# A change to a kernel

A Trainium2 kernel in raw Bass. Each change is traced through the code before it is run; then its result is given, and at the end why.

## The inputs

From the reference program:

~~~python
D_MODEL = 1024
BATCH = 1
SEQ = 256
DEPTH = 2
CHUNK = 64
Q_BLOCK = 128
EPS = 1e-6
A_HEADS = 4
A_QK_DIM = 32
A_V_DIM = 64
B_HEADS = 6
B_DIM = 64
CONV_WIDTH = 4
C_HEADS = 6
C_Q_LORA = 192
C_KV_LORA = 128
C_NOPE = 64
C_ROPE = 32
C_V_DIM = 64
ROPE_THETA = 10000.0
D_MIX = A_HEADS * A_V_DIM + B_HEADS * B_DIM + C_HEADS * C_V_DIM
IN_SIZES = (A_HEADS * A_QK_DIM, A_HEADS * A_QK_DIM, A_HEADS * A_QK_DIM, A_HEADS * A_QK_DIM, A_HEADS * A_V_DIM,
            B_HEADS * B_DIM, B_HEADS * B_DIM, B_HEADS * B_DIM, B_HEADS * B_DIM, B_HEADS, B_HEADS,
            C_Q_LORA, C_KV_LORA, C_ROPE)
IN_WIDTH = sum(IN_SIZES)
D_FF = 3584
N_EXPERTS = 8
TOP_K = 2
EXPERT_BLOCK = 256
kernel_name = "hybrid_hymba_diff_mlstm_mla_moe_block"
~~~

The reference program's inputs, by name, type and shape:

~~~text
x: float32 [1, 256, 1024]
c: float32 [1, 1024]
positions: int32 [1, 256]
w_ada: float32 [2, 2, 1024, 3072]
b_ada: float32 [2, 2, 3072]
g_norm: float32 [2, 4, 1024]
w_in: float32 [2, 1024, 2668]
w_out: float32 [2, 1024, 1024]
lam_q1: float32 [2, 32]
lam_k1: float32 [2, 32]
lam_q2: float32 [2, 32]
lam_k2: float32 [2, 32]
g_diff: float32 [2, 64]
w_conv: float32 [2, 4, 768]
b_conv: float32 [2, 768]
b_igate: float32 [2, 6]
b_fgate: float32 [2, 6]
g_mlstm: float32 [2, 384]
g_q_lat: float32 [2, 192]
g_kv_lat: float32 [2, 128]
w_uq: float32 [2, 192, 576]
w_ukv: float32 [2, 128, 768]
w_gate_d: float32 [1, 1024, 3584]
w_up_d: float32 [1, 1024, 3584]
w_down_d: float32 [1, 3584, 1024]
w_router: float32 [1, 1024, 8]
b_router: float32 [1, 8]
w_gate_e: float32 [1, 8, 1024, 3584]
w_up_e: float32 [1, 8, 1024, 3584]
w_down_e: float32 [1, 8, 3584, 1024]
~~~

## The kernel

This version passes the check below. Parts that the changes do not touch are left out, as marked.

~~~python
from contextlib import ExitStack
import numpy as np
import concourse.bass as bass
from concourse import mybir
F32 = mybir.dt.float32
F32R = mybir.dt.float32r
I32 = mybir.dt.int32
U32 = mybir.dt.uint32
ALU = mybir.AluOpType
ACT = mybir.ActivationFunctionType
AX = mybir.AxisListType
P = 128
T, D, L = 256, 1024, 2
TB = T // P
KD = D // P
CHUNK, EPS = 64, 1e-6
AH, AQ, AV = 4, 32, 64
BH, BD, CW = 6, 64, 4
CH, CQL, CKV, CN, CR, CV = 6, 192, 128, 64, 32, 64
FF, NE = 3584, 8
# ... lines 21 to 27 left out
SLOTS, SW = 7, 256
FT = FF // P
STAGES = FT // 2
EARLY = SLOTS - D // SW
USES = 3 * STAGES
# ... lines 33 to 35 left out
HI = 3
WIDE = 192
SLOTS_E = 2 * SLOTS
C_ID, C_TRI, C_CAUS, C_MU, C_MK, C_IOTA, C_ROT, C_FREQ, C_SEL, C_END = 0, 128, 256, 384, 512, 640, 1152, 1184, 1185, 1193
PAIRS = 2 * T
# ... lines 41 to 62 left out
def weight_uses():
# ... lines 64 to 79 left out
    for s in range(STAGES):
# ... lines 81 to 83 left out
        uses.append(("down", 0, s))
# ... lines 85 to 88 left out
def expert_uses():
    uses = []
    for s in range(STAGES):
        uses += [("gu", s, 0), ("gu", s, 1)]
        if s:
            uses.append(("down", s - 1))
    return uses + [("down", STAGES - 1)]
def pack_weights(inputs):
# ... lines 97 to 101 left out
    for kind, a, b in weight_uses():
# ... lines 103 to 108 left out
        elif kind == "down":
# ... lines 110 to 113 left out
def pack_experts(inputs):
    uses = expert_uses()
    out = np.empty((NE, len(uses), P, KD * SW), np.float32)
    tall = {k: inputs[f"w_{k}_e"][0].reshape(NE, KD, P, STAGES, SW) for k in ("gate", "up")}
    flat = inputs["w_down_e"][0].reshape(NE, STAGES, 2, P, D)
    for i, (kind, s, *half) in enumerate(uses):
        if kind == "down":
            out[:, i].reshape(NE, P, 2, D)[...] = flat[:, s].transpose(0, 2, 1, 3)
        else:
            for g, name in enumerate(("gate", "up")):
                k = slice(half[0] * KD // 2, (half[0] + 1) * KD // 2)
# ... lines 125 to 183 left out
def build(nc, ap, out, ypairs):
# ... lines 185 to 188 left out
    expert_at = {u: i for i, u in enumerate(expert_list)}
    assert len(expert_list) == USES and USES % SLOTS_E == 0
# ... lines 191 to 196 left out
    with ExitStack() as ctx:
        def sb(name, shape, dt=F32):
            return ctx.enter_context(nc.sbuf_tensor(name, shape, dt))
        def ps(name, shape):
            return ctx.enter_context(nc.psum_tensor(name, shape, F32))
        def sem(name):
            return ctx.enter_context(nc.semaphore(name))
# ... lines 204 to 211 left out
        with nc.sbuf_tensor("ring_parts", [P, SLOTS, KD * SW], F32R) as ring_parts:
# ... lines 213 to 216 left out
        with nc.sbuf_tensor("scr_parts", [P, KD * T], F32R) as scr_parts:
            pass
        scr = sb("scr", [P, KD, T])
        with nc.sbuf_tensor("h_parts", [P, 2, KD, T], F32R) as h_parts:
            pass
        tok = sb("tok", [P, TB, D])
        mixT = sb("mixT", [P, KD, T])
        con = sb("con", [P, C_END])
# ... lines 225 to 238 stand in the diff
        lam_in = sb("lam_in", [AQ, 4, L])
        lam_pr = sb("lam_pr", [AQ, 2, L])
        lam_e = sb("lam_e", [P, 2, L])
        lam_v = sb("lam_v", [P, L, 2])
# ... lines 243 to 263 left out
        with nc.sbuf_tensor("parts", [P, ARENA], F32R) as parts:
# ... lines 265 to 319 left out
        h_hi, h_lo = h_parts[:, 0, :, :], h_parts[:, 1, :, :]
# ... lines 321 to 324 left out
        sel = cut_parts("ffn", TB, PAIRS)
        cut("ffn", KD * SW - TB * PAIRS)
        w_hi_e = [scr_parts[:, :], parts[:, 0:KD * SW], cut_parts("ffn", KD * SW)]
        assert len(w_hi_e) == HI
        x_hi, x_lo = ([h_parts[:, i, :, j * P:(j + 1) * P] for j in range(TB)] for i in range(2))
# ... lines 330 to 334 left out
        xs = cut("ffn", KD * PAIRS + PAIRS)
# ... lines 336 to 345 left out
        zero8 = cut("route", NE)
        slot = cut("route", 2 * TB)
        msq = cut("route", TB)
        rstd = cut("route", TB)
# ... lines 350 to 356 stand in the diff
        y2 = tok
        ring_at = top["ffn"]
        ring_e = [ring[:, (n_before + i) % SLOTS, :, :] for i in range(SLOTS)] + [cut("ffn", KD, SW) for _ in range(SLOTS_E - SLOTS)]
        w_lo_e = [ring_parts[:, (n_before + i) % SLOTS, :] for i in range(SLOTS)]
        w_lo_e += [parts[:, ring_at + i * KD * SW:ring_at + (i + 1) * KD * SW] for i in range(SLOTS_E - SLOTS)]
# ... lines 362 to 366 left out
        iota = con[:, C_IOTA:C_IOTA + PAIRS]
# ... lines 368 to 382 left out
        params = [(prow[a:b, i, :], src) for i, rows_ in enumerate((rows1, rows2)) for a, b, src in rows_]
# ... lines 384 to 398 left out
        landed_e = [sem(f"landed_e{i}") for i in range(SLOTS_E)]
# ... lines 400 to 444 left out
        gu_full = sem("gu_full")
        silu_done = sem("silu_done")
        act_ready = sem("act_ready")
# ... lines 448 to 452 left out
        hlo_ready = sem("hlo_ready")
        table_ready = sem("table_ready")
        sel_ready = sem("sel_ready")
        xg_full = sem("xg_full")
# ... lines 457 to 462 stand in the diff
        end_full = sem("end_full")
        y1_scaled = sem("y1_scaled")
        y_summed = sem("y_summed")
        ysq_ready = sem("ysq_ready")
        msq_ready = sem("msq_ready")
        end_rstd = sem("end_rstd")
        conv_hi = sem("conv_hi")
        conv_lo = sem("conv_lo")
        x_split = sem("x_split")
        hi_used = sem("hi_used")
# ... lines 473 to 481 left out
        KINDS = ("gate", "up", "down")
        def dense_use(kind, s):
            return 3 * s + KINDS.index(kind)
        def split_free(d):
            s, kind = divmod(d - SPLITS, 3)
            return (down_done if kind == 2 else gu_full), 2 * s + 2
        def split_after(t):
            s = t // 2 + 1
            if s == STAGES:
                return []
            return [dense_use("down", s)] if t % 2 else [dense_use("gate", s), dense_use("up", s)]
# ... lines 493 to 496 left out
        def experts(eng, name, emit, first_variant=128):
# ... lines 498 to 504 left out
            with nc.body(label("next"), valid_engines=own):
                eng.reg_add(turn, turn, 1)
                eng.br_lt(turn, NE, on_true=label("pick"), on_false=label("done"))
# ... lines 508 to 524 left out
            nc.switch_bb(label("done"))
        def blocks(n):
            return [(j, min(P, n - j * P)) for j in range((n + P - 1) // P)]
        def gate_up_of(m, u):
            w = SW if m > 32 else P
            if m == P:
                return PG[:, u % 2, 0:w], PG[:, u % 2, w:2 * w], slice(0, P), w
            return PG[0:P // 2, u % 2, 0:w], PG[P // 2:P, u % 2, 0:w], slice(P // 2, P), w
# ... lines 533 to 537 left out
        def units(n):
            bl = blocks(n)
            return [(s * len(bl) + j, s, j, m) for s in range(STAGES) for j, m in bl]
# ... lines 541 to 546 left out
        def at_unit(e, n, u):
            return e * FT + (FT + (u + 1) * (2 // len(blocks(n))))
        def at_own(e, n, u):
            return e * FT + (u + 1) * (2 // len(blocks(n)))
        def turns(n):
            bl = [(j, m) for j, m in blocks(n)]
            return [(i, j, m) for i, (j, m) in enumerate(sorted(bl, key=lambda x: x[1]))]
# ... lines 554 to 563 left out
        def _(sp):
# ... lines 565 to 573 left out
            for u, (kind, a, b) in enumerate(uses):
                if u >= SLOTS:
                    sp.wait_ge(*last_reader(*uses[u - SLOTS]))
# ... lines 577 to 582 left out
                src = ap["weights"][0:1, at:at + P * n].rearrange("o (p c) -> p (o c)", p=P)
                if n < KD * SW:
                    src = src.rearrange("p (k c) -> p k c", k=KD)
                at += P * n
                sp.dma_start(slot, src).then_inc(landed[slot_of[u]], 16)
            def expert_use(i, e):
                slot = ring_e[i % SLOTS_E].rearrange("p k c -> p (k c)")
                src = ap["experts"][bass.ds(e * (USES * P) + i * P, P), :]
                sp.dma_start(slot, src).then_inc(landed_e[i % SLOTS_E], 16)
            def last_use(i, e):
                kind, s = expert_list[(i - SLOTS_E) % USES][0:2]
                return down_done if kind == "down" else gu_full, e * FT + ((FT if i >= SLOTS_E else 0) + 2 * s + 2)
            for i in range(EARLY):
                sp.wait_ge(*last_reader(*uses[n_before - SLOTS + i]))
                expert_use(i, 0)
            sp.wait_ge(y_full, 3)
            with sp.Fori(0, NE - 1) as e:
                for i in range(EARLY, USES):
                    sp.wait_ge(*last_use(i, e))
                    expert_use(i, e)
                for i in range(EARLY):
                    sp.wait_ge(*last_use(i, e + 1))
                    expert_use(i, e + 1)
# ... lines 606 to 611 stand in the diff
            sp.wait_ge(out_done, 16 * TB)
        @block.tensor
        def _(pe):
            mm = nc.tensor.matmul
# ... lines 616 to 633 left out
            def stats(kind, n, q):
# ... lines 635 to 645 left out
                for b in range(TB):
                    last = mm(bank[:, b:b + 1], s4[:, b * P:(b + 1) * P], ones[:, 0:1], start=True, stop=True)
# ... lines 648 to 651 left out
                for b in range(TB):
                    last = mm(bank[:, b * P:(b + 1) * P], ones[:, :], diag[:, b, :], start=True, stop=True)
# ... lines 654 to 679 left out
            def split_product(out_, w, x, c, first, last):
                c = slice(c, c + P)
# ... lines 682 to 696 left out
            def down_tile(t):
                d = dense_use("down", t // 2)
                pe.wait_ge(split_lo, d + 1)
                for k in range(KD):
                    last = split_product(Yk[:, k, :], d % SPLITS, (act_hi[:, t % 2, :], act_lo[:, t % 2, :]),
                                         t % 2 * D + k * P, t == 0 and k % 2 == 0, t == FT - 1)
                return last
            def mixer(l):
# ... lines 705 to 726 left out
                def a_unit(h, b):
# ... lines 728 to 730 left out
                    r = slice(AQ * h, AQ * (h + 1))
# ... lines 732 to 838 left out
                for i in range(4):
                    bank = take_sc((("rot", i), l))
                    src = qall[CN:CN + CR, 2 * i:2 * i + 2, :].rearrange("p h t -> p (h t)") if i < 3 else zT[CN:CN + CR, :]
                    n = 2 * T if i < 3 else T
                    mm(bank[CN:CN + CR, 0:n], rot, src, start=True, stop=True).then_inc(sc_full, 1)
# ... lines 844 to 888 left out
                for h in range(BH):
# ... lines 890 to 897 left out
                    r = slice(BD * (h % 2), BD * (h % 2) + BD)
# ... lines 899 to 944 left out
                for c in range(D // SW):
                    s = slot("out", c)
                    for j in range(2):
                        for k in range(KD):
                            last = mm(Yk[:, 2 * c + j, :], ring[:, s, k, j * P:(j + 1) * P], mixT[:, k, :],
# ... lines 950 to 974 left out
            for t in range(FT + 1):
                if t < FT:
                    if t >= 2:
                        pe.wait_ge(act_ready, t - 1)
                    gu_tile(t).then_inc(gu_full, 1)
                if t == 3:
                    ada_columns(ADA_DENSE)
                if t >= 1:
                    pe.wait_ge(act_ready, t)
# ... lines 984 to 1005 left out
            for b in range(TB):
                last = mm(bank[:, b * NE:(b + 1) * NE], s4[:, b * P:(b + 1) * P], strip_sum, start=True, stop=True)
# ... lines 1008 to 1020 left out
            for k in range(KD):
                f = slice(k * P, (k + 1) * P)
# ... lines 1023 to 1028 left out
            pe.sem_inc(ye_ready, 2)
            def landed_unit(e, *unit):
                i = expert_at[unit]
                pe.wait_ge(landed_e[i % SLOTS_E], e * (16 * USES // SLOTS_E) + 16 * (i // SLOTS_E + 1))
                return ring_e[i % SLOTS_E].rearrange("p k c -> p (k c)")
            def turn(e, n, u, m):
                pe.wait_ge(act_ready, at_unit(e, n, u))
# ... lines 1036 to 1039 left out
                    last = mm(tr[u % 2][:, f * P:(f + 1) * P], actK[r, u % 2, f * P:(f + 1) * P], ident[r, :],
                              start=True, stop=True)
                last.then_inc(tp_full, 2 // len(blocks(n)))
            def expert_whole(e, n):
                def gate_up(s):
# ... lines 1045 to 1050 stand in the diff
                        for i in range(P // n):
                            last = mm(bank[i * n:(i + 1) * n, 0:width], xe[:, k, 0:n],
                                      w[k // 4][:, k % 4, i * width:(i + 1) * width], start=(k == 0), stop=(k == KD - 1))
                    last.then_inc(gu_full, 2)
                def down(s):
                    w = landed_unit(e, "down", s).rearrange("p (f c) -> p f c", f=2)
                    pe.wait_ge(at_ready, at_own(e, n, s))
                    if s == 0:
                        pe.wait_ge(ye_ready, e * 2 + 2)
                    for f in range(2):
                        for o, c, width in outputs(0, n):
                            last = mm(o, actT[:, s % 2, f, 0:n], w[:, f, c:c + width],
                                      start=(s == 0 and f == 0), stop=(s == STAGES - 1 and f == 1))
                    last.then_inc(down_done, 2)
                for i in range(STAGES + 2):
                    if i < STAGES:
                        gate_up(i)
                    if 1 <= i <= STAGES:
# ... lines 1069 to 1085 stand in the diff
                        for k in range(KD // 2):
# ... lines 1087 to 1092 stand in the diff
                            last = mm(bank[:, 0:n], lo[:, k, i // 2, i % 2, :], h_parts[:, 0, h * KD // 2 + k, 0:n],
                                      start=False, stop=(h == 1 and k == KD // 2 - 1), skip_group_check=True)
                    if h == 1:
                        last.then_inc(gu_full, 2)
                def down_rest(s):
                    w = landed_unit(e, "down", s).rearrange("p (f c) -> p f c", f=2)
                    pe.wait_ge(act_ready, e * FT + FT + 2 * s + 2)
                    if s == 0:
                        pe.wait_ge(ye_ready, e * 2 + 2)
                    for f in range(2):
                        for o, c, width in outputs(1, n - P):
                            last = mm(o, wide_act[:, f, P:n], w[:, f, c:c + width],
                                      start=(s == 0 and f == 0), stop=(s == STAGES - 1 and f == 1))
                    last.then_inc(down_done, 1)
                def down_part(s, a, w, opens=False, closes=False):
                    w = w.rearrange("p (f c) -> p f c", f=2)
                    for f in range(2):
                        for o, c, width in outputs(0, P):
                            last = mm(o, a[:, s % 2, f, :], w[:, f, c:c + width],
                                      start=(opens and s == 0 and f == 0), stop=(closes and s == STAGES - 1 and f == 1))
                    return last
                def down(s):
                    q = expert_at["down", s]
                    hi_ready(e, q)
                    pe.wait_ge(at_ready, e * FT + 2 * s + 2)
                    down_part(s, at_hi, w_hi_e[q % HI], opens=True)
# ... lines 1119 to 1136 stand in the diff
                step = 2 // len(bl)
                def gate_up_part(s, h, x, w, opens=False, closes=False):
                    w = w.rearrange("p (k c) -> p k c", k=KD // 2)
                    for i, j, m in bl:
                        bank = PG[:, (s * len(bl) + i) % 2, :]
                        for k in range(KD // 2):
                            last = mm(bank, x[j][:, h * KD // 2 + k, :], w[:, k, :],
                                      start=(opens and k == 0), stop=(closes and k == KD // 2 - 1))
# ... lines 1145 to 1166 stand in the diff
                        u = s * len(bl) + i
                        for f in range(2):
                            for o, c, width in outputs(j, m):
                                last = mm(o, a[:, u % 2, f, :], w[:, f, c:c + width],
                                          start=(opens and s == 0 and f == 0), stop=(closes and s == STAGES - 1 and f == 1))
                        if closes:
                            last.then_inc(down_done, step)
                    return last
                def down(s):
                    q = expert_at["down", s]
                    if s == 0:
                        pe.wait_ge(ye_ready, e * 2 + 2)
                    hi_ready(e, q)
                    pe.wait_ge(at_ready, at_own(e, n, s * len(bl) + len(bl) - 1))
                    down_part(s, at_hi, w_hi_e[q % HI], opens=True)
                    down_part(s, at_lo, w_hi_e[q % HI]).then_inc(hi_used, 1)
                    lo_ready(e, q)
                    down_part(s, at_hi, w_lo_e[q % SLOTS_E], closes=True)
                for s in range(STAGES + 1):
                    if s < STAGES:
                        gate_up(s)
                    if s:
                        down(s - 1)
                    if s < STAGES:
                        for i, j, m in bl:
                            turn(e, n, s * len(bl) + i, m)
            def expert(e, n):
                pe.wait_ge(xe_ready, e + 1)
# ... lines 1195 to 1207 left out
        def _(act_e):
# ... lines 1209 to 1236 left out
            def mixer(l):
# ... lines 1238 to 1339 left out
                run(mixT[:, 0:2, :], bank.rearrange("p (a t) -> p a t", a=2), ACT.Copy, scale=gd[:, l:l + 1]).then_inc(free, 1)
                bank, free = tr_item("mt3")
                run(mixT[:, 6:8, :], bank.rearrange("p (a t) -> p a t", a=2), ACT.Copy).then_inc(free, 1)
            ae.dma_start(con[:, :], ap["consts"]).then_inc(x_in, 16)
            ae.dma_start(tok[:, :, :], ap["x"][0].rearrange("(b p) d -> p b d", p=P)).then_inc(x_in, 16)
            with nc.allow_non_contiguous_dma(reason="a few hundred single parameters, once"):
                for dst, src in params:
                    ae.dma_start(dst, src).then_inc(param_in, 16)
# ... lines 1348 to 1376 left out
            for i in range(2):
                k = slice(i * KD // 2, (i + 1) * KD // 2)
# ... lines 1379 to 1382 left out
            for t in range(FT):
                ae.wait_ge(gu_full, t + 1)
                if t >= 2:
                    ae.wait_ge(act_ready, t - 1)
# ... lines 1387 to 1391 left out
            squares_post(1, down_done, FT)
# ... lines 1393 to 1406 left out
            for k in range(0, KD, 2):
                ae.wait_ge(xg_full, k + 1)
                run(xs[:, k * PAIRS:(k + 1) * PAIRS], xg_banks[k], ACT.Copy).then_inc(xs_ready, 1)
            for b in range(TB):
                ae.sem_inc(y_stored[b], 16)
            ae.wait_ge(table_ready, 1)
            ae.wait_ge(xs_ready, KD)
            def silu(e, n, u, m):
                gate, up, r, width = gate_up_of(m, u)
                ae.wait_ge(gu_full, at_unit(e, n, u))
# ... lines 1417 to 1425 stand in the diff
            def turned_hi(e, n, u, m):
                ae.wait_ge(tp_full, at_own(e, n, u))
                if u >= 2:
                    ae.wait_ge(down_done, at_unit(e, n, u - 2))
                run(at_hi[:, u % 2, :, 0:m], turned_of(m, u), ACT.Copy).then_inc(athi_ready, 2 // len(blocks(n)))
# ... lines 1431 to 1437 stand in the diff
                def evict(s):
                    ae.wait_ge(gu_full, e * FT + FT + 2 * s + 2)
                    for i, pair in enumerate((PG, TRB)):
                        last = run(wide_lo[:, 2 * i:2 * i + 2, 0:n], pair[:, :, n:2 * n], ACT.Copy)
                    last.then_inc(low_copied, 1)
                    ae.wait_ge(act_ready, e * FT + FT + 2 * s + 1)
# ... lines 1444 to 1451 stand in the diff
                    elif s < STAGES - 1:
                        weights_hi(e, expert_at["gu", s + 1, 0])
                    evict(s)
                    if 0 < s < STAGES - 1:
                        weights_hi(e, expert_at["gu", s + 1, 1])
                    weights_hi(e, expert_at["down", s])
# ... lines 1458 to 1465 stand in the diff
                    while done < min(3 * s + 5, USES):
                        weights_hi(e, done)
                        done += 1
                    for i, j, m in bl:
                        turned_hi(e, n, s * len(bl) + i, m)
                    if done < USES:
                        weights_hi(e, done)
                        done += 1
# ... lines 1474 to 1479 stand in the diff
                for j, m in blocks(n):
                    for piece, c, width in outputs(j, m):
                        if c < D // 2:
                            last = run(yeK[0:m, j, c:c + width], piece, ACT.Copy)
                last.then_inc(ye_ready, 1)
                ae.wait_ge(ye_ready, e * 2 + 4)
                start = ae.value_load(first[0:1, bass.ds(e, 1)], min_val=0, max_val=PAIRS)
                for j, m in blocks(n):
# ... lines 1488 to 1493 stand in the diff
                run(y1[:, b, :], y1[:, b, :], ACT.Copy, scale=gt2[:, b, 0:1]).then_inc(y1_scaled, 1)
            for b in range(TB):
                ae.wait_ge(y_summed, b + 1)
                run(mixT[:, 4 * b:4 * b + 4, :].rearrange("p k t -> p (k t)"), y2[:, b, :], ACT.Square,
                    accum_out=msq[:, b:b + 1]).then_inc(ysq_ready, 1)
        @block.vector
        def _(ve):
# ... lines 1501 to 1515 left out
            def mean(kind, n):
                bank, free = tr_item(kind, n, "partial")
                V.tensor_copy(s4[:, :], bank[:, 0:T]).then_inc(free, 1)
# ... lines 1519 to 1521 left out
                for b in range(TB):
                    last = V.tensor_scalar(diag[:, b, :], ident, root_[:, b:b + 1], None, ALU.mult)
# ... lines 1524 to 1545 left out
            def ada(third):
# ... lines 1547 to 1551 left out
                m = slice(g * KD, (g + 1) * KD)
# ... lines 1553 to 1561 left out
            def mixer(l):
# ... lines 1563 to 1632 left out
                G = slice(0, BH)
                zero = scr[G, 7, :]
                mark(V.scalar_tensor_tensor(g_f[G, :], g_f[G, :], 0.0, g_e[G, :], ALU.min, ALU.subtract))
                settle()
                mark(V.tensor_tensor_scan(g_b[G, :], g_f[G, :], zero, 0.0, ALU.add, ALU.add))
                settle()
                mark(V.tensor_tensor(g_a[G, :], g_i[G, :], g_b[G, :], ALU.subtract))
                settle()
                mark(V.tensor_tensor_scan(g_m[G, :], g_a[G, :], zero, 0.0, ALU.max, ALU.max))
                settle()
                mark(V.scalar_tensor_tensor(g_b[G, :], g_b[G, :], -1.0, g_m[G, :], ALU.mult, ALU.subtract))
                settle()
                V.tensor_scalar(g_m[G, :], g_m[G, :], -1.0, None, ALU.mult).then_inc(gates_ready, 1)
# ... lines 1646 to 1748 left out
                V.tensor_copy(mixT[:, 5, :], bank[:, T:2 * T]).then_inc(free, 1)
# ... lines 1750 to 1787 left out
            for l in range(L):
                mark(V.tensor_tensor(lam_v[:, l, 1:2], lam_e[:, 1, l:l + 1], lam_e[:, 0, l:l + 1], ALU.subtract))
# ... lines 1790 to 1801 left out
            def split(d):
                ve.wait_ge(split_hi, d + 1)
                V.tensor_tensor(w_lo[d % SPLITS],
                                ring[:, slot_of[slot_of_dense(d)], :, :].rearrange("p k c -> p (k c)"),
                                w_hi[d % SPLITS].bitcast(F32), ALU.subtract).then_inc(split_lo, 1)
            for i in range(2):
                k = slice(i * KD // 2, (i + 1) * KD // 2)
                ve.wait_ge(h_hi_ready, i + 1)
                V.tensor_tensor(h_lo[:, k, :], hT[:, k, :], h_hi[:, k, :].bitcast(F32), ALU.subtract).then_inc(h_lo_ready, 1)
            for d in range(3):
                split(d)
            for t in range(FT):
# ... lines 1814 to 1820 left out
                V.tensor_tensor(act_lo[:, t % 2, :], act[:, t % 2, :], act_hi[:, t % 2, :].bitcast(F32),
                                ALU.subtract).then_inc(act_ready, 1)
# ... lines 1823 to 1832 left out
            V.tensor_copy(s4[:, :], bank[:, 0:T]).then_inc(free, 1)
# ... lines 1834 to 1843 left out
            V.tensor_tensor(gt2[:, :, 0:1], mx8[:, :, 1:2], mx8[:, :, 0:1], ALU.subtract).then_inc(gap_ready, 1)
# ... lines 1845 to 1852 left out
            for q in range(4):
                o = slice((q % 2) * 512, (q % 2 + 1) * 512)
                ve.wait_ge(htok_ready, q + 1)
                V.tensor_tensor(htok_lo[:, q // 2, o], Y[:, q, :], htok_hi[:, q // 2, o].bitcast(F32),
                                ALU.subtract).then_inc(hlo_ready, 1)
# ... lines 1858 to 1862 left out
            mark(V.tensor_tensor(upto, upto, total, ALU.subtract))
# ... lines 1864 to 1884 left out
            ve.sem_inc(table_ready, 1)
# ... lines 1886 to 1892 left out
            for k in range(1, KD, 2):
                ve.wait_ge(xg_full, k + 1)
                V.tensor_copy(xs[:, k * PAIRS:(k + 1) * PAIRS], xg_banks[k]).then_inc(xs_ready, 1)
            def gated(e, n, u, m):
                gate, up, r, width = gate_up_of(m, u)
                ve.wait_ge(silu_done, at_unit(e, n, u))
                V.tensor_tensor(actK[r, u % 2, 0:width], up, sgK[r, u % 2, 0:width],
                                ALU.mult).then_inc(act_ready, 2 // len(blocks(n)))
            def weights_lo(e, q):
                ve.wait_ge(conv_hi, e * USES + q + 1)
                V.tensor_tensor(w_lo_e[q % SLOTS_E], ring_e[q % SLOTS_E].rearrange("p k c -> p (k c)"),
                                w_hi_e[q % HI].bitcast(F32), ALU.subtract).then_inc(conv_lo, 1)
            def turned_lo(e, n, u, m):
# ... lines 1906 to 1908 left out
                V.tensor_tensor(at_lo[:, u % 2, :, 0:m], turned_of(m, u), at_hi[:, u % 2, :, 0:m].bitcast(F32),
                                ALU.subtract).then_inc(at_ready, 2 // len(blocks(n)))
            def turned_whole(e, n, u, m):
                ve.wait_ge(tp_full, at_own(e, n, u))
# ... lines 1913 to 1930 stand in the diff
                        ve.wait_ge(at_ready, e * FT + 2 * s)
                    for f, pair in enumerate((PG, TRB)):
                        last = V.tensor_tensor(wide_gu[:, f, :, 0:n], pair[:, :, 0:n], wide_lo[:, 2 * f:2 * f + 2, 0:n], ALU.add)
                    last.then_inc(act_ready, 1)
                    ve.wait_ge(silu_done, e * FT + FT + 2 * s + 2)
                    V.tensor_tensor(wide_act[:, :, 0:n], wide_act[:, :, 0:n], wide_gu[:, :, 0, 0:n],
                                    ALU.mult).then_inc(act_ready, 1)
                    ve.wait_ge(athi_ready, e * FT + 2 * s + 2)
                    V.tensor_tensor(at_lo[:, s % 2, :, :], wide_act[:, :, 0:P], at_hi[:, s % 2, :, :].bitcast(F32),
                                    ALU.subtract).then_inc(at_ready, 2)
                def down_lo(s):
                    ve.wait_ge(down_done, e * FT + FT + 2 * s + 1)
                    weights_lo(e, expert_at["down", s])
                for q in range(HI):
                    weights_lo(e, q)
                for s in range(STAGES):
                    if s == 0:
                        weights_lo(e, expert_at["gu", 1, 1])
                    else:
                        down_lo(s - 1)
                        if s < STAGES - 1:
                            weights_lo(e, expert_at["gu", s + 1, 0])
                    gated_wide(s)
                    if 0 < s < STAGES - 1:
                        weights_lo(e, expert_at["gu", s + 1, 1])
# ... lines 1956 to 1968 stand in the diff
                for s in range(STAGES):
                    for i, j, m in bl:
                        gated(e, n, s * len(bl) + i, m)
                    while done < min(3 * s + 5, USES):
                        weights_lo(e, done)
                        done += 1
                    for i, j, m in bl:
                        turned_lo(e, n, s * len(bl) + i, m)
                    if done < USES:
                        weights_lo(e, done)
# ... lines 1979 to 1984 stand in the diff
                for j, m in blocks(n):
                    for piece, c, width in outputs(j, m):
# ... lines 1987 to 1992 stand in the diff
            for b in range(TB):
                ve.wait_ge(y1_scaled, b + 1)
                ve.wait_ge(y_back[b], 32)
                V.scalar_tensor_tensor(y2[:, b, :], y2[:, b, :], gt2[:, b, 3:4], y1[:, b, :], ALU.mult,
# ... lines 1997 to 2013 left out
        def _(po):
            G = nc.gpsimd
            def roots(name, n):
                G.tensor_tensor(rs[:, MS[name], 0:n], ms[:, MS[name], 0:n], half[:, 0:n], ALU.pow).then_inc(rstd_ready, 1)
            def norm_roots(kind, n):
                po.wait_ge(*tr_done(kind, n, "total"))
                G.tensor_tensor(root_[:, :], meps[:, :], half[:, 0:TB], ALU.pow).then_inc(rstd_ready, 1)
            def update(n):
                for k in range(KD // 2):
                    po.wait_ge(upd_ready, KD * n + k + 1)
                    G.tensor_tensor(xT[:, k, :], xT[:, k, :], scr[:, k, :], ALU.add).then_inc(x_upd, 1)
            def mixer(l):
                for b in range(TB):
                    po.wait_ge(*pj_done(f"lat{b}", l))
                G.tensor_copy(latn[:, :, 320:352], lat[:, :, LATW - CR:LATW]).then_inc(kr_ready, 1)
                po.wait_ge(mean_ready, 3 * l + 1)
                po.wait_ge(kr_ready, l + 1)
                roots(("c", l), 4)
                R = slice(CN, CN + CR)
                cs = cos[R, :].rearrange("p (o t) -> p o t", o=1)
                po.wait_ge(*pj_done("uq1", l))
                po.wait_ge(*pj_done("uq2", l))
                po.wait_ge(rope_set, 2)
                po.wait_ge(rstd_ready, RS[("c", l)] + 1)
                G.tensor_tensor(qcos[R, 0:CH, :], qall[R, :, :], cs.to_broadcast([CR, CH, T]), ALU.mult).then_inc(qcos_ready, 1)
                G.tensor_tensor(qcos[R, CH, :], zT[R, :], cos[R, :], ALU.mult).then_inc(qcos_ready, 1)
                po.wait_ge(*sc_done("rot", 3, l))
                po.wait_ge(qcos_ready, 2 * (l + 1))
                G.tensor_copy(kall[R, :, :], kro[R, :].rearrange("p (o t) -> p o t", o=1).to_broadcast([CR, CH, T])).then_inc(rope_done, 1)
                po.wait_ge(obt_tanh, l + 1)
                po.wait_ge(rope_done, l + 1)
                G.tensor_scalar(obt, obt, 1.0, 0.5, ALU.add, ALU.mult).then_inc(obt_ready, 1)
                po.wait_ge(mean_ready, 3 * l + 2)
                roots(("a", l), 8)
                po.wait_ge(mean_ready, 3 * l + 3)
                roots(("b", l), 12)
            G.memset(ones[:, :], 1.0).then_inc(const_set, 1)
            G.memset(half[:, :], -0.5).then_inc(const_set, 1)
            G.memset(ccol[:, :, :], 0.0).then_inc(const_set, 1)
            G.memset(wr[:, :, NE:32], 0.0).then_inc(const_set, 1)
            po.wait_ge(const_set, 4)
# ... lines 2055 to 2063 left out
            po.wait_ge(y_full, 3)
            G.memset(xs[:, KD * PAIRS:], 0.0).then_inc(pad_zero, 1)
            po.wait_ge(pad_zero, 1)
            po.wait_ge(xs_ready, KD)
            po.wait_ge(table_ready, 1)
            with po.Fori(0, NE) as e:
# ... lines 2070 to 2076 stand in the diff
            for b in range(TB):
                po.wait_ge(y_stored[b], 16 * NE + 16)
            for b in range(TB):
                for c, to in enumerate((y1, y2)):
                    po.indirect_dma_start(to[:, b, :], None, ypairs[0:PAIRS, :],
                                          bass.IndirectOffsetOnAxis(row_of[:, 2 * b + c:2 * b + c + 1], 0)).then_inc(y_back[b], 16)
            for b in range(TB):
                po.wait_ge(msq_ready, b + 1)
                G.tensor_tensor(rstd[:, b:b + 1], msq[:, b:b + 1], half[:, 0:1], ALU.pow).then_inc(end_rstd, 1)
# ... lines 2086 to 2088 left out
def kernel(**inputs):
# ... lines 2090 to 2100 left out
    ypairs = nc.dram_tensor("ypairs", (PAIRS + T, D), F32, kind="Internal").ap()
# ... lines 2102 to 2104 left out
~~~

## The check

Each version is built for the chip and then run in the instruction-level simulator with its race detector on. The run must end, and the outputs must be finite and agree with the reference within bounds. A version can fail by a data race, a semaphore race, a deadlock, NaN or inf, wrong values, a read of memory that it has not written, or a refusal by the build. The simulator fills memory that was never written with NaN and refuses most reads of bytes that still belong to an earlier tile. The race detector takes semaphore waits and drains, with what follows from them, as order. Queue order serves between TensorE's matmuls and transposes, except in the row-tile case below; on another engine it does not order a compute instruction's write after an earlier compute instruction's read, whatever the distance. It also counts as data races, when nothing orders them, two engines on one PSUM bank and 32-partition quadrant, reads included; two matmuls from different row tiles of one tiling mode into one bank and quadrant; and two Pool instructions in which different Q7 cores both read or both write the same 16 partitions, the cores being counted from each operand's start partition. A wait on an engine's compute instruction covers its earlier compute instructions. Most reads of SBUF or PSUM bytes last written under another tensor's name are refused, padding included.

## Change 1, to the kernel above

~~~diff
--- before.py
+++ after.py
@@ -225,14 +225,15 @@
         ones = sb("ones", [P, P])
         pcol = sb("pcol", [P, 2, P])
         ccol = sb("ccol", [P, KD, 32])
-        s4 = sb("s4", [P, T])
+        strip = sb("strip", [P, 2 * T])
+        s4 = strip[:, 0:T]
         with nc.sbuf_tensor("arow_parts", [P, 2 * SW], F32R) as arow_parts:
             pass
         arow = sb("arow", [P, 2, SW])
         prow = arow[:, :, 0:P]
         meps = sb("meps", [P, TB])
         root_ = sb("root_", [P, TB])
-        diag = sb("diag", [P, TB, P])
+        diag = strip[:, T:2 * T].rearrange("p (b t) -> p b t", b=TB)
         mod = sb("mod", [P, 2 * L, 24])
         gs = sb("gs", [P, 2 * L, KD])
         gg = sb("gg", [P, 2 * L, KD])
@@ -350,7 +351,7 @@
         wide_lo = con[:, C_TRI:C_TRI + 4 * WIDE].rearrange("p (b t) -> p b t", b=4)
         wide_gu = shaped(rope[:, 0:4 * WIDE], 2, 2, WIDE)
         wide_act = wide_gu[:, :, 1, :]
-        xe = mixT
+        xe = strip[:, :].rearrange("p (k t) -> p k t", k=KD)
         yeK = hT.rearrange("p k t -> p (k t)").rearrange("p (b d) -> p b d", b=TB)
         htok_hi, htok_lo = (h_parts[:, i, :, :].rearrange("p k t -> p (k t)").rearrange("p (b d) -> p b d", b=TB) for i in range(2))
         y1 = scr.rearrange("p k t -> p (k t)").rearrange("p (b d) -> p b d", b=TB)
@@ -457,6 +458,8 @@
         xs_ready = sem("xs_ready")
         pad_zero = sem("pad_zero")
         xe_ready = sem("xe_ready")
+        xr_ready = sem("xr_ready")
+        x_rest = sem("x_rest")
         y_stored = [sem(f"y_stored{i}") for i in range(TB)]
         y_back = [sem(f"y_back{i}") for i in range(TB)]
         diag8_ready = sem("diag8_ready")
@@ -606,6 +609,9 @@
             for i in range(EARLY, USES):
                 sp.wait_ge(*last_use(i, NE - 1))
                 expert_use(i, NE - 1)
+            for i in range(HI):
+                sp.wait_ge(*last_use(i, NE))
+                sp.sem_inc(landed_e[i], 16)
             for b in range(TB):
                 sp.wait_ge(out_ready, b + 1)
                 sp.dma_start(out[0][b * P:(b + 1) * P, :], y1[:, b, :]).then_inc(out_done, 16)
@@ -1045,6 +1051,10 @@
                     w = [landed_unit(e, "gu", s, h).rearrange("p (k c) -> p k c", k=KD // 2) for h in range(2)]
                     if s >= 2:
                         pe.wait_ge(act_ready, at_unit(e, n, s - 2))
+                    if s < 2:
+                        hi_ready(e, s + 1)
+                    if s == 1:
+                        pe.sem_inc(hi_used, USES)
                     bank = PG[:, s % 2, :]
                     width = gate_up_of(n, s)[3]
                     for k in range(KD):
@@ -1069,17 +1079,15 @@
                         turn(e, n, i - 1, n)
                     if i >= 2:
                         down(i - 2)
-                pe.sem_inc(hi_used, USES)
             def hi_ready(e, q):
                 pe.wait_ge(conv_hi, e * USES + q + 1)
             def lo_ready(e, q):
                 pe.wait_ge(conv_lo, e * USES + q + 1)
             def expert_wide(e, n):
                 banks = [PG[:, 0, :], PG[:, 1, :], tr[0], tr[1]]
-                def gate_up_half(s, h):
+                def gate_up_high(s, h):
                     q = expert_at["gu", s, h]
                     hi = w_hi_e[q % HI].rearrange("p (k g f c) -> p k f g c", k=KD // 2, g=2, f=2)
-                    lo = w_lo_e[q % SLOTS_E].rearrange("p (k g f c) -> p k f g c", k=KD // 2, g=2, f=2)
                     hi_ready(e, q)
                     for i, bank in enumerate(banks):
                         both = bank[:, 0:2 * n].rearrange("p (v t) -> p v t", v=2)
@@ -1087,6 +1095,9 @@
                             last = mm(both, hi[:, k, i // 2, i % 2, :], h_parts[:, :, h * KD // 2 + k, 0:n],
                                       start=(h == 0 and k == 0), stop=False, skip_group_check=True)
                     last.then_inc(hi_used, 1)
+                def gate_up_low(s, h):
+                    q = expert_at["gu", s, h]
+                    lo = w_lo_e[q % SLOTS_E].rearrange("p (k g f c) -> p k f g c", k=KD // 2, g=2, f=2)
                     lo_ready(e, q)
                     for i, bank in enumerate(banks):
                         for k in range(KD // 2):
@@ -1119,18 +1130,21 @@
                     down_part(s, at_lo, w_hi_e[q % HI]).then_inc(hi_used, 1)
                     lo_ready(e, q)
                     down_part(s, at_hi, w_lo_e[q % SLOTS_E], closes=True).then_inc(down_done, 1)
-                pe.wait_ge(x_split, e * 4 + 4)
-                for s in range(STAGES + 1):
+                pe.wait_ge(x_split, e * 4 + 6)
+                gate_up_high(0, 0)
+                gate_up_high(0, 1)
+                gate_up_low(0, 0)
+                gate_up_low(0, 1)
+                for s in range(1, STAGES + 1):
                     if s < STAGES:
-                        if s:
-                            pe.wait_ge(act_ready, e * FT + FT + 2 * s - 1)
-                        gate_up_half(s, 0)
-                    if s:
-                        down_rest(s - 1)
+                        pe.wait_ge(act_ready, e * FT + FT + 2 * s - 1)
+                        gate_up_high(s, 0)
+                        gate_up_low(s, 0)
+                    down_rest(s - 1)
                     if s < STAGES:
-                        gate_up_half(s, 1)
-                    if s:
-                        down(s - 1)
+                        gate_up_high(s, 1)
+                        gate_up_low(s, 1)
+                    down(s - 1)
                 pe.sem_inc(tp_full, FT)
             def expert_split(e, n):
                 bl = turns(n)
@@ -1145,22 +1159,32 @@
                         if closes:
                             last.then_inc(gu_full, step)
                     return last
+                def gate_up_high(s, h):
+                    q = expert_at["gu", s, h]
+                    hi_ready(e, q)
+                    gate_up_part(s, h, x_hi, w_hi_e[q % HI], opens=(h == 0))
+                    gate_up_part(s, h, x_lo, w_hi_e[q % HI]).then_inc(hi_used, 1)
+                def gate_up_low(s, h):
+                    q = expert_at["gu", s, h]
+                    lo_ready(e, q)
+                    gate_up_part(s, h, x_hi, w_lo_e[q % SLOTS_E], closes=(h == 1))
                 def gate_up(s):
                     for i, j, m in bl:
                         u = s * len(bl) + i
                         if u >= 2:
                             pe.wait_ge(act_ready, at_unit(e, n, u - 2))
-                    for h in range(2):
-                        q = expert_at["gu", s, h]
-                        hi_ready(e, q)
-                        if s == 0 and h == 0:
-                            pe.wait_ge(x_split, e * 4 + 2)
-                        gate_up_part(s, h, x_hi, w_hi_e[q % HI], opens=(h == 0))
-                        if s == 0 and h == 0:
-                            pe.wait_ge(x_split, e * 4 + 4)
-                        gate_up_part(s, h, x_lo, w_hi_e[q % HI]).then_inc(hi_used, 1)
-                        lo_ready(e, q)
-                        gate_up_part(s, h, x_hi, w_lo_e[q % SLOTS_E], closes=(h == 1))
+                    if s == 0:
+                        pe.wait_ge(x_split, e * 4 + 6)
+                        if n > WIDE:
+                            pe.wait_ge(x_rest, e * 2 + 2)
+                        gate_up_high(s, 0)
+                        gate_up_high(s, 1)
+                        gate_up_low(s, 0)
+                    else:
+                        gate_up_high(s, 0)
+                        gate_up_low(s, 0)
+                        gate_up_high(s, 1)
+                    gate_up_low(s, 1)
                 def down_part(s, a, w, opens=False, closes=False):
                     w = w.rearrange("p (f c) -> p f c", f=2)
                     for i, j, m in bl:
@@ -1417,9 +1441,9 @@
                 if u >= 2:
                     ae.wait_ge(act_ready, at_unit(e, n, u - 2))
                 run(sgK[r, u % 2, 0:width], gate, ACT.Silu).then_inc(silu_done, 2 // len(blocks(n)))
-            def weights_hi(e, q):
+            def weights_hi(e, q, not_first=True):
                 ae.wait_ge(landed_e[q % SLOTS_E], e * (16 * USES // SLOTS_E) + 16 * (q // SLOTS_E + 1))
-                if q >= HI:
+                if q >= HI or not_first:
                     ae.wait_ge(hi_used, e * USES + (q - HI + 1))
                     ae.wait_ge(conv_lo, e * USES + (q - HI + 1))
                 run(w_hi_e[q % HI], ring_e[q % SLOTS_E].rearrange("p k c -> p (k c)"), ACT.Copy).then_inc(conv_hi, 1)
@@ -1431,7 +1455,7 @@
             def expert_whole(e, n):
                 for u, s, j, m in units(n):
                     silu(e, n, u, m)
-                ae.sem_inc(conv_hi, USES)
+                ae.sem_inc(conv_hi, USES - HI)
                 ae.sem_inc(athi_ready, FT)
                 ae.sem_inc(low_copied, STAGES)
             def expert_wide(e, n):
@@ -1444,8 +1468,6 @@
                     run(wide_gu[:, :, 0, 0:n], wide_gu[:, :, 0, 0:n], ACT.Silu).then_inc(silu_done, 2)
                     ae.wait_ge(act_ready, e * FT + FT + 2 * s + 2)
                     run(at_hi[:, s % 2, :, :], wide_act[:, :, 0:P], ACT.Copy).then_inc(athi_ready, 2)
-                for q in range(HI):
-                    weights_hi(e, q)
                 for s in range(STAGES):
                     if s == 0:
                         weights_hi(e, expert_at["gu", 1, 1])
@@ -1458,8 +1480,7 @@
             def expert_split(e, n):
                 bl = turns(n)
                 done = HI + 1
-                for q in range(done):
-                    weights_hi(e, q)
+                weights_hi(e, HI)
                 for s in range(STAGES):
                     for i, j, m in bl:
                         silu(e, n, s * len(bl) + i, m)
@@ -1474,6 +1495,8 @@
                 ae.sem_inc(low_copied, STAGES)
             def expert(e, n):
                 (expert_whole if n < P else expert_split if n % P == 0 else expert_wide)(e, n)
+                for q in range(HI):
+                    weights_hi(e + 1, q)
                 ae.wait_ge(down_done, e * FT + 2 * FT)
                 for b in range(TB):
                     ae.wait_ge(y_stored[b], e * 16 + 16)
@@ -1488,6 +1511,8 @@
                     ae.dma_start(ypairs[bass.ds(start + j * P, m), :], yeK[0:m, j, :]).then_inc(y_stored[j], 16)
                 if len(blocks(n)) == 1:
                     ae.sem_inc(y_stored[1], 16)
+            for q in range(HI):
+                weights_hi(0, q, not_first=False)
             experts(ae, "act", expert)
             for b in range(TB):
                 ae.wait_ge(y_back[b], 32)
@@ -1913,18 +1938,22 @@
                 if u >= 2:
                     ve.wait_ge(down_done, at_unit(e, n, u - 2))
                 V.tensor_copy(actT[:, u % 2, :, 0:m], turned_of(m, u)).then_inc(at_ready, 2 // len(blocks(n)))
+            def tokens_split(e):
+                ve.wait_ge(xr_ready, e + 1)
+                c = slice(0, WIDE)
+                V.tensor_copy(h_parts[:, 0, :, c], mixT[:, :, c]).then_inc(x_split, 2)
+                ve.wait_ge(x_split, e * 4 + 4)
+                V.tensor_tensor(h_parts[:, 1, :, c], mixT[:, :, c], h_parts[:, 0, :, c].bitcast(F32),
+                                ALU.subtract).then_inc(x_split, 2)
             def expert_whole(e, n):
+                ve.wait_ge(conv_hi, e * USES + HI)
+                ve.sem_inc(conv_lo, USES)
+                ve.sem_inc(x_rest, 2)
                 for u, s, j, m in units(n):
                     gated(e, n, u, m)
                     turned_whole(e, n, u, m)
-                ve.sem_inc(conv_lo, USES)
-                ve.sem_inc(x_split, 4)
             def expert_wide(e, n):
-                ve.wait_ge(xe_ready, e + 1)
-                V.tensor_copy(h_parts[:, 0, :, 0:n], xe[:, :, 0:n]).then_inc(x_split, 2)
-                ve.wait_ge(x_split, e * 4 + 2)
-                V.tensor_tensor(h_parts[:, 1, :, 0:n], xe[:, :, 0:n], h_parts[:, 0, :, 0:n].bitcast(F32),
-                                ALU.subtract).then_inc(x_split, 2)
+                ve.sem_inc(x_rest, 2)
                 def gated_wide(s):
                     ve.wait_ge(low_copied, e * STAGES + (s + 1))
                     if s:
@@ -1956,13 +1985,14 @@
                 down_lo(STAGES - 1)
             def expert_split(e, n):
                 bl = turns(n)
-                ve.wait_ge(xe_ready, e + 1)
-                for i, j, m in bl:
-                    V.tensor_copy(x_hi[j], xe[:, :, j * P:(j + 1) * P]).then_inc(x_split, 2 // len(bl))
-                ve.wait_ge(x_split, e * 4 + 2)
-                for i, j, m in bl:
-                    V.tensor_tensor(x_lo[j], xe[:, :, j * P:(j + 1) * P], x_hi[j].bitcast(F32),
-                                    ALU.subtract).then_inc(x_split, 2 // len(bl))
+                if n > WIDE:
+                    c = slice(WIDE, n)
+                    V.tensor_copy(h_parts[:, 0, :, c], mixT[:, :, c]).then_inc(x_rest, 1)
+                    ve.wait_ge(x_rest, e * 2 + 1)
+                    V.tensor_tensor(h_parts[:, 1, :, c], mixT[:, :, c], h_parts[:, 0, :, c].bitcast(F32),
+                                    ALU.subtract).then_inc(x_rest, 1)
+                else:
+                    ve.sem_inc(x_rest, 2)
                 done = HI + 1
                 for q in range(done):
                     weights_lo(e, q)
@@ -1979,6 +2009,7 @@
                         done += 1
             def expert(e, n):
                 (expert_whole if n < P else expert_split if n % P == 0 else expert_wide)(e, n)
+                tokens_split(e + 1)
                 ve.wait_ge(down_done, e * FT + 2 * FT)
                 for b in range(TB):
                     ve.wait_ge(y_stored[b], e * 16 + 16)
@@ -1987,6 +2018,8 @@
                         if c >= D // 2:
                             last = V.tensor_copy(yeK[0:m, j, c:c + width], piece)
                 last.then_inc(ye_ready, 1)
+            ve.sem_inc(x_split, 2)
+            tokens_split(0)
             experts(ve, "dve", expert)
             def halves(banks):
                 return [(banks[i], slice(i * 512, (i + 1) * 512)) for i in range(2)]
@@ -2070,7 +2103,12 @@
                 start = po.value_load(first[0:1, bass.ds(e, 1)], min_val=0, max_val=PAIRS)
                 po.wait_ge(gu_full, e * FT + FT)
                 src = xs[:, bass.ds(start, KD * PAIRS)].rearrange("p (k s) -> p k s", k=KD)
-                G.tensor_copy(xe[:, :, :], src[:, :, 0:T]).then_inc(xe_ready, 1)
+                po.wait_ge(x_split, e * 4 + 2)
+                G.tensor_copy(xe, src[:, :, 0:P // 2]).then_inc(xe_ready, 1)
+                G.tensor_copy(mixT[:, :, :], src[:, :, 0:T]).then_inc(xr_ready, 1)
+            po.sem_inc(xr_ready, 1)
+            po.wait_ge(x_split, 4 * NE + 6)
+            po.wait_ge(conv_hi, USES * NE + HI)
             po.wait_ge(down_done, FT * NE + FT)
             for k in range(KD):
                 G.tensor_scalar(diag8[:, k, :], ident, gg[:, 3, k:k + 1], None, ALU.mult).then_inc(diag8_ready, 1)
~~~

### Trace

1. The diff, in order.
 - `strip` [P, 512] replaces `s4` (256) and `diag` (256).
 - `xe` moves from `mixT` to `strip`, viewed as [P, 8, 64].
 - New semaphores are `xr_ready` and `x_rest`.
 - SP adds three `sem_inc(landed_e[i], 16)` after the last expert.
 - PE whole adds `hi_ready(e, s + 1)` for s < 2, and moves `sem_inc(hi_used, USES)` to s == 1.
 - PE wide and split divide gate/up into high and low parts. Stage 0 runs high, high, low, low, and the `x_split` threshold becomes 4e+6.
 - ACT hoists `weights_hi` for q = 0..2 to the end of the previous expert, with a prologue for expert 0 and a dummy round for e = NE.
 - DVE hoists token splitting into `tokens_split` (columns 0:192). `x_rest` covers 192:256, and e = NE gets a dummy round.
 - Pool copies `xe` and then `mixT`. After its loop come `sem_inc(xr_ready, 1)` and two waits.

2. Constants: STAGES 14, FT 28, USES 42, SLOTS_E 14, EARLY 3, HI 3, NE 8. Use indices are gu(0,h) = h, gu(s,h) = 3s-1+h, down(s) = 3s+4 up to 12, and down(13) = 41.

3. Space: 1 KiB + 1 KiB becomes 2 KiB, so there is no growth. Could Pool overwrite live `s4` or `diag`? Pool waits `xs_ready` KD and `gu_full` FT. The `xs` copies follow the xg matmuls, and the printed PE reads of `s4` precede those. `xe` holds 64 columns for each k, and `gate_up_of` packs at most 64 tokens below P. Pool writes it all before PE reads it under `xe_ready`. Closed by `po.wait_ge(xs_ready, KD)`.

4. `landed_e[0..2]`: eight experts give 3*16 each, or 384, and SP's extra 16 gives 400. `weights_hi(8, q)` asks for 8*48+16 = 400. `last_use(i, 8)` names uses 28, 29 and 30 (down 8, gu(10,0), gu(10,1)) of expert 7, so those DMAs had landed. The count closes.

5. `conv_hi` on the whole path: the previous round gave 42e+3, and `USES - HI` = 39 makes 42(e+1). The next three give 42(e+1)+3. Can ACT's `sem_inc` pass its conversions? `silu` waits for `gu_full`, and PE's stage 1 waited for `conv_hi` 42e+3, so the order holds. `conv_lo` is incremented only after `ve.wait_ge(conv_hi, e * USES + HI)`, and that third conversion had waited for `conv_lo` 42e. `hi_used` is ordered likewise.

6. Could SP reload slots 0..2 while ACT reads them? On the whole path, stage 0's `gu_full` follows `conv_hi` 42e+2 (slots 0 and 1), and stage 1's follows 42e+3 (slot 2). On the other paths, `lo_ready` precedes the closing low product. Closed by `hi_ready(e, s + 1)` and `lo_ready(e, q)`.

7. Reuse of w_hi: `weights_hi(e+1, 0)` waits for `hi_used` 42e+40, which is use 39 of e, the previous holder of buffer 0. For q = 2 it waits for 42e+42, use 41. `conv_lo` guards DVE's reads equally. A middle trip such as q = 20 waits for 42e+18, use 17, the same buffer. In the prologue, w_hi 1 overlies `sel`, whose readers finish before `ae.wait_ge(xs_ready, KD)`.

8. Reordered stage 0, wide: banks 0..3 start only at h == 0, k == 0, then high(0,1), low(0,0) and low(0,1) accumulate. Low stops at h == 1, k == 3. Later stages keep gu(s,0), gu(s,1), down(s-1), so the `hi_used` order matches q. Split with n = 256 opens each of its two banks once. Nothing clears a live partial sum.

9. Is there a cycle? DVE's `tokens_split(e+1)` needs Pool's copy e+1, which needs `gu_full` 28(e+2) and `x_split` 4e+6. Neither needs the eviction of expert e. ACT's early conversions need `hi_used`, `conv_lo` and landed data, all from expert e or SP. For e = 8, Pool and SP supply the extra increments. No deadlock appears.

10. `x_split`: the initial 2 lets Pool copy for e = 0, then the values are 4 and 6. For e = 3 Pool waits for 14 and DVE makes 16 and 18. The last round makes 36 and 38, and Pool waits for 4*8+6 = 38. `x_rest` gains 2 on every path. PE's n = 256 path waits for 2e+2, and DVE's wait for 2e+1 precedes its in-place subtract.

11. Which bytes are these? `h_parts` is allocated and released just before `tok` and `mixT`. It is 2*8*256*4 = 16384 bytes per partition; `tok` is 8192 and `mixT` is 8192. By the same placement as `scr_parts` over `scr`, `h_parts[:, 0]` is `tok` and `h_parts[:, 1]` is `mixT`. `tokens_split` is therefore in place: it reads `mixT` and writes the low part over it as `h_parts`.

12. Is the name right in ordinary rounds? For e = 0, Pool writes `mixT`, then DVE reads it and overwrites 0:192 as `h_parts`. For e = 1, `G.tensor_copy(mixT[:, :, :], ...)` renews all 256 columns before `xr_ready` 2. The same holds through e = 7. The rest columns 192:256 are still last written as `mixT` when the n = 256 path reads them.

13. Round e = 8: Pool's loop covers 0..7, then only `po.sem_inc(xr_ready, 1)` runs, with no copy. `tokens_split(7)` ended with a write to `h_parts[:, 1, :, 0:192]`, the same bytes. After expert 7, `tokens_split(e + 1)` waits for `xr_ready` 9 and issues `V.tensor_copy(h_parts[:, 0, :, c], mixT[:, :, c])`. It reads as `mixT` bytes last written as `h_parts`. The check refuses that read, whatever variants were picked.

14. The ACT dummy has the same shape when expert 7 is wide or split. `weights_lo` wrote uses 28..30 into `ring_parts` slots, SP only increments, and `weights_hi(8, q)` reads them through `ring`. This depends on the routing; with a whole expert 7 the last writer is the DMA.

15. One more place: `po.sem_inc(xr_ready, 1)` follows copy 7 with no wait for its completion. The Trainium skill's PSUM page says a sequencer instruction waits only for dispatch of earlier ones. Could DVE's wait for `xr_ready` 8 be met by this increment instead of the copy's? On silicon it could, a semaphore race. The check, however, lets a wait on an engine's instruction cover its earlier ones, where both are compute instructions, and both increments are Pool's, so whether it reports this is open.

16. The end: `scr` (w_hi 0, later `y1`) is guarded by `conv_hi` 339 and `tok` by `x_split` 38, both before the indirect DMAs.

17. Weighing: the counts, PSUM groups and ring reuse hold. The stale-name read of `mixT` in the dummy token split is met on every schedule that reaches the end. The ring read is possible, and the `xr_ready` overlap would be earlier but depends on how the detector treats two Pool increments. The forecast is a refused read of bytes belonging to another tensor, with the semaphore race as the alternative.

Verdict before the run: it reads memory that it has not written, or goes out of bounds (chance of passing: 12 in 100).

### Result

The version failed with a semaphore race.

~~~text
SemaphoreRace: DVE (I-17025) waits for semaphore $189 xr_ready >= 8, which can be met by Pool (I-17651) (incremented it to 8) and also by Pool (I-17654) (incremented it to 9): on hardware the wait may pass after either.
~~~

## Trying a fix

Step 15 found it: I-17654 is `po.sem_inc(xr_ready, 1)`, whose 9 can meet DVE's wait for 8 before I-17651, the copy. The repair needs an increment ordered after that wait, `x_split` 34. Steps 13 and 14 still refuse the dummy reads, so real writes replace both increments.

~~~diff
--- before.py
+++ after.py
@@ -612,5 +612,5 @@
             for i in range(HI):
                 sp.wait_ge(*last_use(i, NE))
-                sp.sem_inc(landed_e[i], 16)
+                expert_use(i, NE - 1)
             for b in range(TB):
                 sp.wait_ge(out_ready, b + 1)
@@ -2107,5 +2107,7 @@
                 G.tensor_copy(xe, src[:, :, 0:P // 2]).then_inc(xe_ready, 1)
                 G.tensor_copy(mixT[:, :, :], src[:, :, 0:T]).then_inc(xr_ready, 1)
-            po.sem_inc(xr_ready, 1)
+            po.wait_ge(gu_full, FT * NE + FT)
+            po.wait_ge(x_split, 4 * NE + 2)
+            G.memset(mixT[:, :, 0:WIDE], 0.0).then_inc(xr_ready, 1)
             po.wait_ge(x_split, 4 * NE + 6)
             po.wait_ge(conv_hi, USES * NE + HI)
~~~

DVE posts `x_split` 34 only after its wait for `xr_ready` 8, so the ninth increment cannot overtake it; `gu_full` 252 frees the low tokens for the memset. The dummy reads then find bytes written as `mixT` and `ring`. Counts stay 9 and 400, and the space is unchanged. No cycle appears, as both new waits need only expert 7's gate and up work. The remaining risk is another bulk increment or a left-out reader. Chance of passing: 77 in 100.

The patched version passed the check.

The run confirms that the patch cures the race; it was not run on a chip. Whether the dummy read of `mixT` would have been refused is untested, and step 14 made its own depend on routing, against "still refuse". Forecast: "both new waits need only expert 7's gate and up work" is false: `x_split` 34 needs `tokens_split(7)`. "The repair needs an increment ordered after that wait" is too strict: a bare increment ordered after copy 7's own, as by a Pool wait for `xr_ready` 8, would also be free of the race. In the patch, `po.wait_ge(x_split, 4 * NE + 2)` gives the missing order; the memset and the loads serve steps 13 and 14. The memset now waits for expert 7's gate/up, and SP makes three loads that only ACT's dummy conversions read.

## Why change 1 failed

An increment that a wait did not count is safe if ordered after that wait, or after the increments it counted; this rule decides the case. Inside the loop, `po.wait_ge(x_split, e * 4 + 2)` gave the first order; the tail added by the change had neither. On a chip, DVE could read `mixT` while Pool writes it, and expert 7 could get wrong tokens.

The trace in hindsight. Step 15 found the very lines and the right hazard, but left open whether the check reports it. It leaned on "lets a wait on an engine's instruction cover its earlier ones". That rule says what a wait covers once an increment is known to have met it; here the question is which increment meets it. Step 17 then ranked step 13 first, although, as it says itself, the overlap is earlier: `tokens_split(7)` comes before the dummy `tokens_split(8)`.

Step 9 accepted Pool's extra increment as a count only. Comparing the tail with the loop's wait on `x_split` would have shown the missing order.

The message reports only the race and does not settle the stale-name reads of steps 13 and 14. The patched version rewrites `mixT` with a memset and the ring slots with DMAs, so its pass does not tell whether the check would have refused either read.

To carry over. When an increment is added to a semaphore, such as a bare one after a loop to feed one extra round, check for each wait that does not count it that it is ordered after that wait, or after the increments which that wait counts. For a bare `sem_inc`, program order after a compute instruction that increments the same semaphore on completion does not give that.
